# Placement in the shared SBUF arena of the scratch for the modulation products that ScalarE and GpSimd accumulate

A Trainium2 kernel in raw Bass, reviewed for correctness before it was run.

## The reference

~~~python
import math
import jax, jax.numpy as jnp
from jax import lax
import numpy as np
D_MODEL = 2048
BATCH = 1
SEQ = 128
DEPTH = 2
DEC_BATCH = 1
DEC_SEQ = 128
PAST_LEN = 128
GRID_W = 64
HEAD_DIM = 128
N_Q_HEADS = D_MODEL // HEAD_DIM
N_KV_HEADS = 4
Q_PER_KV = N_Q_HEADS // N_KV_HEADS
ATTN_WIDTH = N_Q_HEADS * HEAD_DIM
KV_WIDTH = N_KV_HEADS * HEAD_DIM
WINDOW = 128
BLOCK = 128
ROPE_BASE = 10000.0
SSD_WIDTH = 2 * D_MODEL
SSD_HEADDIM = 64
N_SSD_HEADS = SSD_WIDTH // SSD_HEADDIM
D_STATE = 128
N_SSD_GROUPS = 8
HEADS_PER_GROUP = N_SSD_HEADS // N_SSD_GROUPS
SSD_CHUNK = 128
D_CONV = 5
BC_WIDTH = N_SSD_GROUPS * D_STATE
CONV_WIDTH = SSD_WIDTH + 2 * BC_WIDTH
EPS = 1e-6
IN_SPLITS = (ATTN_WIDTH, KV_WIDTH, KV_WIDTH, ATTN_WIDTH, CONV_WIDTH, SSD_WIDTH, N_SSD_HEADS, N_SSD_HEADS, D_MODEL, D_MODEL)
IN_WIDTH = 19584
kernel_name = 'bidir_ssd_swa_hybrid_dit_step'
def split_cols(x, sizes):
    offsets = np.cumsum(np.array(sizes))[:-1].tolist()
    return jnp.split(x, offsets, axis=-1)
def rmsnorm(x, g):
    xf = x.astype(jnp.float32)
    y = xf * lax.rsqrt(jnp.mean(xf * xf, axis=-1, keepdims=True) + EPS)
    return (y * g.astype(jnp.float32)).astype(x.dtype)
def axial_rope(x):
    length = x.shape[1]
    rows = length // GRID_W
    t_row = jnp.repeat(jnp.arange(rows), GRID_W)
    t_col = jnp.tile(jnp.arange(GRID_W), rows)
    sec = HEAD_DIM // 2
    half = sec // 2
    freqs = ROPE_BASE ** (-jnp.arange(half, dtype=jnp.float32) / half)
    def rot(xs, pos):
        ang = pos.astype(jnp.float32)[:, None] * freqs[None, :]
        cos = jnp.cos(ang)[None, :, None, :]
        sin = jnp.sin(ang)[None, :, None, :]
        x1 = xs[..., :half].astype(jnp.float32)
        x2 = xs[..., half:].astype(jnp.float32)
        return jnp.concatenate([x1 * cos - x2 * sin, x2 * cos + x1 * sin], axis=-1)
    out = jnp.concatenate([rot(x[..., :sec], t_row), rot(x[..., sec:], t_col)], axis=-1)
    return out.astype(x.dtype)
def centred_conv(u, w, b):
    out = lax.conv_general_dilated(
        u, w[:, None, :].astype(u.dtype), window_strides=(1,),
        padding=[(D_CONV // 2, D_CONV // 2)],
        dimension_numbers=('NWC', 'WIO', 'NWC'),
        feature_group_count=u.shape[-1])
    return out + b.astype(u.dtype)
def mixer_inputs(x, cond, norm_g, w_mod, b_mod, w_in, conv_w, conv_b):
    shift, scale, gate = jnp.split(jax.nn.silu(cond) @ w_mod + b_mod, 3, axis=-1)
    h = rmsnorm(x, norm_g) * (1 + scale) + shift
    q, k, v, z_a, xbc, z_s, dt_f, dt_b, g_a, g_s = split_cols(h @ w_in, IN_SPLITS)
    xbc = jax.nn.silu(centred_conv(xbc, conv_w, conv_b))
    xs, b_ssm, c_ssm = split_cols(xbc, (SSD_WIDTH, BC_WIDTH, BC_WIDTH))
    bsz, length = x.shape[:2]
    q = q.reshape(bsz, length, N_Q_HEADS, HEAD_DIM)
    k = k.reshape(bsz, length, N_KV_HEADS, HEAD_DIM)
    v = v.reshape(bsz, length, N_KV_HEADS, HEAD_DIM)
    return q, k, v, z_a, xs, b_ssm, c_ssm, z_s, dt_f, dt_b, g_a, g_s, gate
def context_attention(q, k, v, sink):
    bsz, lc = q.shape[:2]
    nq = lc // BLOCK
    scale = HEAD_DIM ** -0.5
    qb = q.reshape(bsz, nq, BLOCK, N_KV_HEADS, Q_PER_KV, HEAD_DIM).transpose(1, 0, 2, 3, 4, 5)
    sink_g = sink.astype(jnp.float32).reshape(1, N_KV_HEADS, Q_PER_KV, 1, 1)
    def one_block(qblk):
        s = jnp.einsum('bqgrd,bkgd->bgrqk', qblk, k).astype(jnp.float32) * scale
        sink_col = jnp.broadcast_to(sink_g, s.shape[:-1] + (1,))
        p = jax.nn.softmax(jnp.concatenate([sink_col, s], axis=-1), axis=-1)[..., 1:]
        return jnp.einsum('bgrqk,bkgd->bqgrd', p.astype(v.dtype), v)
    o = lax.map(one_block, qb)
    return o.transpose(1, 0, 2, 3, 4, 5).reshape(bsz, lc, ATTN_WIDTH)
def latent_attention(q, k, v, kc, vc, sink):
    bsz, length = q.shape[:2]
    nb = length // BLOCK
    lc = kc.shape[1]
    scale = HEAD_DIM ** -0.5
    qb = q.reshape(bsz, nb, BLOCK, N_KV_HEADS, Q_PER_KV, HEAD_DIM)
    pad = ((0, 0), (BLOCK, BLOCK), (0, 0), (0, 0))
    kp = jnp.pad(k, pad).reshape(bsz, nb + 2, BLOCK, N_KV_HEADS, HEAD_DIM)
    vp = jnp.pad(v, pad).reshape(bsz, nb + 2, BLOCK, N_KV_HEADS, HEAD_DIM)
    kb = jnp.concatenate([kp[:, :-2], kp[:, 1:-1], kp[:, 2:]], axis=2)
    vb = jnp.concatenate([vp[:, :-2], vp[:, 1:-1], vp[:, 2:]], axis=2)
    qpos = jnp.arange(nb)[:, None] * BLOCK + jnp.arange(BLOCK)[None, :]
    kpos = jnp.arange(nb)[:, None] * BLOCK - BLOCK + jnp.arange(3 * BLOCK)[None, :]
    mask = ((jnp.abs(qpos[:, :, None] - kpos[:, None, :]) <= WINDOW)
            & (kpos[:, None, :] >= 0) & (kpos[:, None, :] < length))
    s_lat = jnp.einsum('bnqgrd,bnkgd->bngrqk', qb, kb).astype(jnp.float32) * scale
    s_lat = jnp.where(mask[None, :, None, None], s_lat, -jnp.inf)
    s_ctx = jnp.einsum('bnqgrd,bkgd->bngrqk', qb, kc).astype(jnp.float32) * scale
    sink_col = jnp.broadcast_to(sink.astype(jnp.float32).reshape(1, 1, N_KV_HEADS, Q_PER_KV, 1, 1),
                                s_ctx.shape[:-1] + (1,))
    p = jax.nn.softmax(jnp.concatenate([sink_col, s_ctx, s_lat], axis=-1), axis=-1)
    p_ctx = p[..., 1:1 + lc].astype(v.dtype)
    p_lat = p[..., 1 + lc:].astype(v.dtype)
    o = (jnp.einsum('bngrqk,bkgd->bnqgrd', p_ctx, vc)
         + jnp.einsum('bngrqk,bnkgd->bnqgrd', p_lat, vb))
    return o.reshape(bsz, length, ATTN_WIDTH)
def ssd_scan(x, dt, a, bm, cm, s0):
    f32 = jnp.float32
    bsz, length = x.shape[:2]
    nc = length // SSD_CHUNK
    g, r, q = N_SSD_GROUPS, HEADS_PER_GROUP, SSD_CHUNK
    xc = x.astype(f32).reshape(bsz, nc, q, g, r, SSD_HEADDIM)
    dtc = dt.reshape(bsz, nc, q, g, r)
    bc = bm.astype(f32).reshape(bsz, nc, q, g, D_STATE)
    cc = cm.astype(f32).reshape(bsz, nc, q, g, D_STATE)
    acs = jnp.cumsum(dtc * a.reshape(g, r), axis=2)
    acs_t = jnp.moveaxis(acs, 2, -1)
    seg = acs_t[..., :, None] - acs_t[..., None, :]
    lower = jnp.tril(jnp.ones((q, q), dtype=bool))
    decay_in = jnp.exp(jnp.where(lower, seg, -jnp.inf))
    cb = jnp.einsum('bcign,bcjgn->bcgij', cc, bc)
    xdt = xc * dtc[..., None]
    y_diag = jnp.einsum('bcgij,bcgrij,bcjgrp->bcigrp', cb, decay_in, xdt)
    acs_last = acs[:, :, -1]
    decay_to_end = jnp.exp(acs_last[:, :, None] - acs)
    chunk_states = jnp.einsum('bcjgn,bcjgr,bcjgrp->bcgrpn', bc, decay_to_end, xdt)
    chunk_decay = jnp.exp(acs_last)
    def step(s, inp):
        dec, st = inp
        return s * dec[..., None, None] + st, s
    s_init = s0.astype(f32).reshape(bsz, g, r, SSD_HEADDIM, D_STATE)
    s_final, s_starts = lax.scan(step, s_init, (jnp.moveaxis(chunk_decay, 1, 0),
                                                 jnp.moveaxis(chunk_states, 1, 0)))
    s_starts = jnp.moveaxis(s_starts, 0, 1)
    y_off = jnp.einsum('bcign,bcgrpn,bcigr->bcigrp', cc, s_starts, jnp.exp(acs))
    y = (y_diag + y_off).reshape(bsz, length, N_SSD_HEADS, SSD_HEADDIM)
    return y.astype(x.dtype), s_final.reshape(bsz, N_SSD_HEADS, SSD_HEADDIM, D_STATE).astype(x.dtype)
def ssd_branch(xs, b_ssm, c_ssm, z_s, dt_f, dt_b, s0_f, s0_b,
               a_log_f, a_log_b, dt_bias_f, dt_bias_b, d_skip, ssd_norm_g):
    bsz, length = xs.shape[:2]
    f32 = jnp.float32
    x4 = xs.reshape(bsz, length, N_SSD_HEADS, SSD_HEADDIM)
    bm = b_ssm.reshape(bsz, length, N_SSD_GROUPS, D_STATE)
    cm = c_ssm.reshape(bsz, length, N_SSD_GROUPS, D_STATE)
    dtf = jax.nn.softplus(dt_f.astype(f32) + dt_bias_f.astype(f32))
    dtb = jax.nn.softplus(dt_b.astype(f32) + dt_bias_b.astype(f32))
    a_f = -jnp.exp(a_log_f.astype(f32))
    a_b = -jnp.exp(a_log_b.astype(f32))
    y_f, s_f = ssd_scan(x4, dtf, a_f, bm, cm, s0_f)
    y_b, s_b = ssd_scan(jnp.flip(x4, 1), jnp.flip(dtb, 1), a_b, jnp.flip(bm, 1), jnp.flip(cm, 1), s0_b)
    y = y_f + jnp.flip(y_b, 1) + d_skip[:, None].astype(x4.dtype) * x4
    y = y.reshape(bsz, length, SSD_WIDTH) * jax.nn.silu(z_s)
    yg = rmsnorm(y.reshape(bsz, length, N_SSD_GROUPS, SSD_WIDTH // N_SSD_GROUPS),
                 ssd_norm_g.reshape(N_SSD_GROUPS, SSD_WIDTH // N_SSD_GROUPS))
    return yg.reshape(bsz, length, SSD_WIDTH), s_f, s_b
def merge(x, o_a, z_a, y_s, g_a, g_s, gate, w_pa, w_ps, w_out):
    branch_a = (o_a * jax.nn.silu(z_a)) @ w_pa
    branch_s = y_s @ w_ps
    merged = jax.nn.sigmoid(g_a) * branch_a + jax.nn.sigmoid(g_s) * branch_s
    return x + gate * (merged @ w_out)
def setup_inputs(seed: int = 0) -> dict:
    key = jax.random.key(seed)
    ks = jax.random.split(key, 26)
    f32 = jnp.float32
    def nrm(k, shape, scale):
        return jax.random.normal(k, shape, f32) * scale
    def dt_bias_init(k):
        dt = jnp.exp(jax.random.uniform(k, (DEPTH, N_SSD_HEADS), f32, math.log(1e-3), math.log(1e-1)))
        return dt + jnp.log(-jnp.expm1(-dt))
    return {
        'x_prompt': nrm(ks[0], (BATCH, SEQ, D_MODEL), 1.0),
        'x_sample': nrm(ks[1], (DEC_BATCH, DEC_SEQ, D_MODEL), 1.0),
        'c': nrm(ks[2], (DEC_BATCH, D_MODEL), 1.0),
        'cache_k': nrm(ks[3], (DEC_BATCH, DEPTH, PAST_LEN, N_KV_HEADS, HEAD_DIM), 1.0),
        'cache_v': nrm(ks[4], (DEC_BATCH, DEPTH, PAST_LEN, N_KV_HEADS, HEAD_DIM), 1.0),
        'state_ssm_fwd': nrm(ks[5], (DEC_BATCH, DEPTH, N_SSD_HEADS, SSD_HEADDIM, D_STATE), 0.1),
        'state_ssm_bwd': nrm(ks[6], (DEC_BATCH, DEPTH, N_SSD_HEADS, SSD_HEADDIM, D_STATE), 0.1),
        'c_ctx': nrm(ks[7], (D_MODEL,), 1.0),
        'norm_g': 1.0 + nrm(ks[8], (DEPTH, D_MODEL), 0.02),
        'w_mod': nrm(ks[9], (DEPTH, D_MODEL, 3 * D_MODEL), 0.5 * D_MODEL ** -0.5),
        'b_mod': nrm(ks[10], (DEPTH, 3 * D_MODEL), 0.02),
        'w_in': nrm(ks[11], (DEPTH, D_MODEL, IN_WIDTH), D_MODEL ** -0.5),
        'conv_w': nrm(ks[12], (DEPTH, D_CONV, CONV_WIDTH), D_CONV ** -0.5),
        'conv_b': nrm(ks[13], (DEPTH, CONV_WIDTH), 0.02),
        'attn_sink': nrm(ks[14], (DEPTH, N_Q_HEADS), 1.0),
        'a_log_fwd': jnp.log(jax.random.uniform(ks[15], (DEPTH, N_SSD_HEADS), f32, 1.0, 16.0)),
        'a_log_bwd': jnp.log(jax.random.uniform(ks[16], (DEPTH, N_SSD_HEADS), f32, 1.0, 16.0)),
        'dt_bias_fwd': dt_bias_init(ks[17]),
        'dt_bias_bwd': dt_bias_init(ks[18]),
        'd_skip': 1.0 + nrm(ks[19], (DEPTH, N_SSD_HEADS), 0.02),
        'ssd_norm_g': 1.0 + nrm(ks[20], (DEPTH, SSD_WIDTH), 0.02),
        'w_pa': nrm(ks[21], (DEPTH, ATTN_WIDTH, D_MODEL), ATTN_WIDTH ** -0.5),
        'w_ps': nrm(ks[22], (DEPTH, SSD_WIDTH, D_MODEL), SSD_WIDTH ** -0.5),
        'w_out': nrm(ks[23], (DEPTH, D_MODEL, D_MODEL), D_MODEL ** -0.5),
        'final_norm_g': 1.0 + nrm(ks[24], (D_MODEL,), 0.02),
    }
def reference(x_prompt, x_sample, c, cache_k, cache_v, state_ssm_fwd, state_ssm_bwd, c_ctx,
              norm_g, w_mod, b_mod, w_in, conv_w, conv_b, attn_sink, a_log_fwd, a_log_bwd,
              dt_bias_fwd, dt_bias_bwd, d_skip, ssd_norm_g, w_pa, w_ps, w_out, final_norm_g):
    xp = x_prompt
    xl = x_sample
    bsz_p = x_prompt.shape[0]
    new_k, new_v, new_sf, new_sb = [], [], [], []
    for l in range(DEPTH):
        q, k, v, z_a, xs, b_ssm, c_ssm, z_s, dt_f, dt_b, g_a, g_s, gate = mixer_inputs(
            xp, c_ctx[None, None, :], norm_g[l], w_mod[l], b_mod[l], w_in[l], conv_w[l], conv_b[l])
        o_a = context_attention(q, k, v, attn_sink[l])
        zero_state = jnp.zeros((bsz_p, N_SSD_HEADS, SSD_HEADDIM, D_STATE), xp.dtype)
        y_s, s_f, s_b = ssd_branch(xs, b_ssm, c_ssm, z_s, dt_f, dt_b, zero_state, zero_state,
                                   a_log_fwd[l], a_log_bwd[l], dt_bias_fwd[l], dt_bias_bwd[l],
                                   d_skip[l], ssd_norm_g[l])
        xp = merge(xp, o_a, z_a, y_s, g_a, g_s, gate, w_pa[l], w_ps[l], w_out[l])
        new_k.append(k)
        new_v.append(v)
        new_sf.append(s_f)
        new_sb.append(s_b)
        q, k, v, z_a, xs, b_ssm, c_ssm, z_s, dt_f, dt_b, g_a, g_s, gate = mixer_inputs(
            xl, c[:, None, :], norm_g[l], w_mod[l], b_mod[l], w_in[l], conv_w[l], conv_b[l])
        o_a = latent_attention(axial_rope(q), axial_rope(k), v, cache_k[:, l], cache_v[:, l], attn_sink[l])
        y_s, _, _ = ssd_branch(xs, b_ssm, c_ssm, z_s, dt_f, dt_b, state_ssm_fwd[:, l], state_ssm_bwd[:, l],
                               a_log_fwd[l], a_log_bwd[l], dt_bias_fwd[l], dt_bias_bwd[l],
                               d_skip[l], ssd_norm_g[l])
        xl = merge(xl, o_a, z_a, y_s, g_a, g_s, gate, w_pa[l], w_ps[l], w_out[l])
    y_prompt = rmsnorm(xp, final_norm_g)
    y_sample = rmsnorm(xl, final_norm_g)
    new_cache_k = jnp.stack(new_k, axis=1)
    new_cache_v = jnp.stack(new_v, axis=1)
    new_state_ssm_fwd = jnp.stack(new_sf, axis=1)
    new_state_ssm_bwd = jnp.stack(new_sb, axis=1)
    return (y_prompt, y_sample, new_cache_k, new_cache_v, new_state_ssm_fwd, new_state_ssm_bwd)
_drawn_inputs = setup_inputs
def setup_inputs(seed=0):
    import zlib
    import numpy as np
    out = dict(_drawn_inputs(seed))
    spreads = {}
    factors = {'cache_k': 5.659,
     'cache_v': 4.789,
     'attn_sink': 8.0,
     'd_skip': 8.0,
     'ssd_norm_g': 8.0,
     'final_norm_g': 2.823}
    for name, (base, spread) in spreads.items():
        noise = np.random.default_rng([zlib.crc32(name.encode()), seed]).standard_normal(out[name].shape)
        drawn = base * np.exp(spread * noise) if base else spread * noise
        out[name] = __import__('jax').numpy.asarray(drawn.astype(out[name].dtype))
    for name, factor in factors.items():
        out[name] = (out[name] * factor).astype(out[name].dtype)
    return out
~~~

## The kernel before

This version failed with a data race:

~~~text
RaceCondition: Single-core race (core 0)
WRITE(arena) without proper synchronization with prior op READ(arena) that updates st_out_b to 128, but this WRITE only waited on st_out_b >= 112. The prior op is SDMA packets on SWDGE queue 0 (qPoolDynamic) engines 0,1,2,3,4,5,6,7,8,9,10,11,12,13,14,15 (#48 on engine 0).
Prior Instruction I-30515 :  PL DMACopy out=[dt.float32@out_state_b_out_set+458752:[[128, 128], [16384, 4], [1, 128]]] in=[dt.float32@arena_set+5888:[[9472, 128], [128, 4], [1, 128]]] queue=qPoolDynamic mode=Copy oob_is_err=True cce_op=AluOpType.bypass single_packet=False ant_dge_precooked=False  update:S[st_out_b]+=16
Current Instruction I-21752 : ACT Activation wait:S[raw_loaded1]>=640 out=[dt.float32@arena_set+6144:[[9472, 128], [1, 1024]]] in=[dt.float32@raw_set+1024:[[5120, 128], [1, 1024]], 0, dt.float32@cond_set+33:[[512, 128], [1, 1]], 0] func=ActivationFunctionType.Copy  update:S[mod_mul]++1
~~~

Parts that the change does not touch are left out, as marked.

~~~python
from contextlib import ExitStack
import concourse.bass as bass
from concourse import mybir
F32 = mybir.dt.float32
F32R = mybir.dt.float32r
ACT = mybir.ActivationFunctionType
ALU = mybir.AluOpType
AX_X = mybir.AxisListType.X
P = 128
D_MODEL = 2048
DEPTH = 2
TOK = 128
HEAD_DIM = 128
N_Q = 16
N_KV = 4
KV_WIDTH = N_KV * HEAD_DIM
SSD_WIDTH = 2 * D_MODEL
HP = 64
NH = SSD_WIDTH // HP
NG = 8
HG = NH // NG
D_STATE = 128
BC_WIDTH = NG * D_STATE
D_CONV = 5
EPS = 1e-6
SCALE = HEAD_DIM ** -0.5
N = 512
KT = D_MODEL // P
IN_SPLITS = (D_MODEL, KV_WIDTH, KV_WIDTH, D_MODEL, SSD_WIDTH + 2 * BC_WIDTH, SSD_WIDTH, 2 * NH, D_MODEL, D_MODEL)
C_Q, C_K, C_V, C_ZA, C_XBC, C_ZS, C_DT, C_GA, C_GS = [sum(IN_SPLITS[:i]) for i in range(9)]
C_BC = C_XBC + SSD_WIDTH
B_K, B_V, B_ZA, B_XBC, B_BC, B_ZS = [c // N for c in (C_K, C_V, C_ZA, C_XBC, C_BC, C_ZS)]
B_GA = C_DT // N
B_GS = B_GA + D_MODEL // N
IN_WIDTH = sum(IN_SPLITS)
PH_DT = 0
PH_BC = PH_DT + 1
PH_SSD = PH_BC + 4
PH_PS = PH_SSD + 2 * NG
PH_KV = PH_PS + 4 * 3
PH_Q = PH_KV + 2
PH_PA = PH_Q + 8
PH_OUT = PH_PA + 8
CHUNKS = PH_OUT + 4
U_BC = 0
U_SSD = U_BC + 2
U_PS = U_SSD + NG
U_KV = U_PS + 4
U_Q = U_KV + 1
U_PA = U_Q + 4
U_OUT = U_PA + 4
USES = U_OUT + 2
PHASES = 9
NQ = 17
K_ID, K_U, K_L, K_COS, K_SIN, K_MOD, K_SEL, K_WIDTH = 0, 128, 256, 384, 512, 640, 648, 712
SLOTS = 5
RING = 4
MOD_N = 1024
FIRST = 4
MOD_CHUNKS = tuple((layer, col) for layer in range(DEPTH) for col in range(6))
GROUP_TILES = 4 * KT
FILLERS = 10 * KT
Z_SLOTS = 16
# ... lines 64 to 83 left out
RAW_TILES = raw_tiles()
def added(m):
    return m - GROUP_TILES if m < FILLERS else m - GROUP_TILES - KT
AHEAD = 2
# ... lines 88 to 103 left out
Z_RUN, Z_LOAD = z_tiles()
# ... lines 105 to 113 left out
LOAD_OF_HALF, LOAD_OF_TILE = raw_order()
HOLDS = dict([(n, ("half", i)) for i, n in enumerate(LOAD_OF_HALF)] + [(n, ("tile", i)) for i, n in LOAD_OF_TILE.items()])
# ... lines 116 to 151 left out
def layout(inputs):
# ... lines 153 to 161 left out
    for name in ("w_ps", "w_pa", "w_out"):
        given[name] = halves(given[name])
    shift, scale, gate = [w_mod[:, :, i * D_MODEL:(i + 1) * D_MODEL].reshape(DEPTH, D_MODEL, -1, n) for i, n in enumerate((N, N, MOD_N))]
    columns = np.concatenate([np.concatenate([shift, scale], axis=3), gate], axis=2)
    given["w_mod"] = columns.reshape(DEPTH, KT, P, 6, MOD_N).transpose(0, 3, 1, 2, 4)
    given["cst"] = constants()
    return given
def build(nc, a, o):
    with ExitStack() as ctx:
        def sb(name, shape, dt=F32):
            return ctx.enter_context(nc.sbuf_tensor(name, shape, dt))
        def sem(name):
            return ctx.enter_context(nc.semaphore(name))
        x_dram = nc.dram_tensor("x_scratch", (2, TOK, D_MODEL), F32).ap()
        gate_dram = nc.dram_tensor("gate_scratch", (2, D_MODEL), F32).ap()
        hT_h = sb("hT_h", [P, KT, 256], F32R)
        hT_l = sb("hT_l", [P, KT, 256], F32R)
        with nc.sbuf_tensor("Zt", [P, Z_SLOTS, MOD_N], F32) as place:
            Zt = place
        Z = sb("Z", [P, 2, 32, 256], F32R)
        yT_h, yT_l = Z[:, 0], Z[:, 1]
        aT_h, aT_l = Z[:, 0, 0:16], Z[:, 0, 16:32]
        mT_h, mT_l = Z[:, 1, 0:16], Z[:, 1, 16:32]
        raw = sb("raw", [P, SLOTS, 2 * N])
        w_h = sb("w_h", [P, 4, 2, N], F32R)
        w_l = sb("w_l", [P, 4, 2, N], F32R)
        X = sb("X", [P, 4096])
        x2 = X[:].rearrange("p (s n) -> p s n", s=2)
        xc = X[:, 0:1024]
        xt = X[:, 1024:2048].rearrange("p (s n) -> p s n", s=2)
        y = X[:, 2048:3072].rearrange("p (s n) -> p s n", s=2)
        zs = X[:, 3072:4096].rearrange("p (s n) -> p s n", s=2)
        arena = sb("arena", [P, 9472])
        used_to = [0]
        def part(n, at=None):
            at = used_to[0] if at is None else at
            used_to[0] = at + n
            assert used_to[0] <= 9472
            return arena[:, at:at + n]
        BCX = part(4352, 0).rearrange("p (t n) -> p t n", n=256)
        BC = BCX[:, 1:17]
        E = [part(512).rearrange("p (d s n) -> p d s n", d=2, s=2) for _ in range(2)]
        xw = part(1024).rearrange("p (d n) -> p d n", d=2)
        ST = part(1024).rearrange("p (d n) -> p d n", d=2)
        yo = part(512)
        yo_b = part(512)
        stload = part(1024).rearrange("p (d t n) -> p d t n", d=2, t=4)
        E += [stload[:, i].rearrange("p t n -> p (t n)").rearrange("p (d s n) -> p d s n", d=2, s=2) for i in range(2)]
        def CB(q):
            return BC[:, q, :].rearrange("p (s n) -> p s n", s=2)
        def CBm(q):
            return BCX[:, q:q + 2, :].rearrange("p d (s n) -> p d s n", s=2)
        def Bt(q):
            return BC[:, NG + q, 0:P]
        h32 = [part(1024, 1024 * i) for i in range(4)]
        sq_dump = part(512, 512)
        rows = part(512, 4096).rearrange("p (t n) -> p t n", t=4)
        arow, dtb = [part(2 * NH) for _ in range(2)]
        xT = part(4096, 5376)
        xn = part(4096, 5376).rearrange("p (s n) -> p s n", s=2)
        dtz, dte, dtu, dtd, dtv, dtT = [part(256, 5376 + 256 * i) for i in range(6)]
        kT = part(1536, 0).rearrange("p (g b n) -> p g b n", g=4, b=3)
        vA = part(1536).rearrange("p (b n) -> p b n", b=3)
        qt = part(1024).rearrange("p (s n) -> p s n", s=2)
        qT = part(1024).rearrange("p (s h n) -> p s h n", s=2, h=4)
        Pc = part(512).rearrange("p (h n) -> p h n", h=4)
        Pl = part(1024).rearrange("p (h n) -> p h n", h=4)
        kraw = Pc.rearrange("p h n -> p (h n)")
        PT = part(1536).rearrange("p (b n) -> p b n", b=3)
        rtmp = PT[:, 0]
        zaT = part(1024)
        sg = part(1024, 8448).rearrange("p (s n) -> p s n", s=2)
        m32 = part(1024, 0).rearrange("p (s n) -> p s n", s=2)
        gb = [part(1024, 1024 + 1024 * i).rearrange("p (s n) -> p s n", s=2) for i in range(2)]
        xch = [part(1024, 3072 + 1024 * i).rearrange("p (s n) -> p s n", s=2) for i in range(2)]
        fng = part(2048, 5376)
        sel32 = part(NH, 4864)
        modg = part(512, 0).rearrange("p (t n) -> p t n", t=2)
        gbias = part(512).rearrange("p (t n) -> p t n", t=2)
        cst = sb("cst", [P, K_SEL])
        ident, Umat, Lmat = cst[:, K_ID:K_ID + P], cst[:, K_U:K_U + P], cst[:, K_L:K_L + P]
        one = cst[0:P, K_U + P - 1:K_U + P]
        sel = sb("sel", [P, NH], F32R)
        cond = sb("cond", [P, KT, 32])
        ones2 = sb("ones2", [P, 2, 32])
        modcol = sb("modcol", [P, DEPTH, 3, KT])
        modsb = sb("modsb", [P, 256])
        chw = sb("chw", [P, 320])
        sink = sb("sink", [P, N_Q])
        mcol = sb("mcol", [P, 2, 2, KT])
        SA = sb("SA", [P, NQ, NH])
        H = sb("H", [P, 2, 2, P], F32R)
        half_exp = sb("half_exp", [P, 2])
        ss = sb("ss", [P, 2])
        ssx = sb("ssx", [P, 2, 4])
        rstd = sb("rstd", [P, 2])
        sm = sb("sm", [P, 6, 8])
        PM = ctx.enter_context(nc.psum_tensor("PM", [P, 4, 512], F32))
        A = ctx.enter_context(nc.psum_tensor("A", [P, 4, 512], F32))
        raw_loaded = [sem(f"raw_loaded{i}") for i in range(SLOTS)]
        z_loaded = [sem(f"z_loaded{i}") for i in range(Z_SLOTS)]
        mod_used = sem("mod_used")
        mod_mul = sem("mod_mul")
        mod_add = [sem("mod_add_dve"), sem("mod_add_pool")]
        hi_ready = sem("hi_ready")
        lo_ready = sem("lo_ready")
        w_used = sem("w_used")
        bank_free = [sem("bank_free0"), sem("bank_free1")]
        phase_done = {e: sem(f"phase_done_{e}") for e in ("pe", "act", "dve", "pool")}
        wait_passed = sem("wait_passed")
        act_chain, dve_chain, pool_chain = sem("act_chain"), sem("dve_chain"), sem("pool_chain")
        S = {}
        def s_(name):
            if name not in S:
                S[name] = sem(name)
            return S[name]
        me = [None]
        DMA = 16
        CR = 0
        ONE = 0
        block = ctx.enter_context(nc.Block())
        def m_banks(q):
            return PM[:, 2:4, :] if isinstance(q, int) and q == 3 else A[:, 0:2, :]
        def slot_free(sp, n):
            if n >= SLOTS:
                kind, i = HOLDS[n - SLOTS]
                if kind == "half":
                    sp.wait_ge(lo_ready, i + 1)
                else:
                    sp.wait_ge(mod_add[0], added(i) + 1)
                    sp.wait_ge(mod_mul, added(i) + 1)
        def half_loaded(eng, k):
            n = LOAD_OF_HALF[k]
            eng.wait_ge(raw_loaded[n % SLOTS], (n // SLOTS + 1) * DMA)
        def half_raw(k, n):
            return raw[:, LOAD_OF_HALF[k] % SLOTS, 0:2 * n].rearrange("p (t n) -> p t n", t=2)
        def hi_half(act, c, i, n=N):
            k = K(c, i)
            half_loaded(act, k)
            if k >= RING:
                act.wait_ge(w_used, k - RING + 1)
            act.activation(w_h[:, k % RING, :, 0:n], half_raw(k, n), ACT.Copy).then_inc(hi_ready, 1)
        def lo_half(dve, c, i, n=N):
            k = K(c, i)
            dve.wait_ge(hi_ready, k + 1)
            dve.tensor_tensor(w_l[:, k % RING, :, 0:n], half_raw(k, n),
                              w_h[:, k % RING, :, 0:n].bitcast(F32), ALU.subtract).then_inc(lo_ready, 1)
        def mm_half(pe, c, i, kind, banks, hi, lo, last=7):
            k, last_kt = K(c, i), 2 * last + 1
            def tok_out(s):
                return banks[:, s, :]
            def ch_out(t):
                return banks[:, t // 2, (t % 2) * 256:(t % 2 + 1) * 256]
            tiles = 1 if kind == "dt" else 4
            mm = None
            pe.wait_ge(hi_ready, k + 1)
            for kk in range(2):
                kt, wh = 2 * i + kk, w_h[:, k % RING, kk, :]
                if kind == "tok":
                    for s in range(2):
                        tk = slice(s * TOK, (s + 1) * TOK)
                        pe.matmul(tok_out(s), hi[:, kt, tk], wh, start=kt == 0, stop=False, skip_group_check=True)
                        pe.matmul(tok_out(s), lo[:, kt, tk], wh, start=False, stop=False, skip_group_check=True)
                else:
                    for t in range(tiles):
                        cs = slice(t * P, (t + 1) * P)
                        pe.matmul(ch_out(t), wh[:, cs], hi[:, kt], start=kt == 0 and t % 2 == 0, stop=False, skip_group_check=True)
                        pe.matmul(ch_out(t), wh[:, cs], lo[:, kt], start=False, stop=False, skip_group_check=True)
            pe.wait_ge(lo_ready, k + 1)
            for kk in range(2):
                kt, wl = 2 * i + kk, w_l[:, k % RING, kk, :]
                if kind == "tok":
                    for s in range(2):
                        mm = pe.matmul(tok_out(s), hi[:, kt, s * TOK:(s + 1) * TOK], wl, start=False, stop=kt == last_kt,
                                       skip_group_check=True)
                else:
                    for t in range(tiles):
                        mm = pe.matmul(ch_out(t), wl[:, t * P:(t + 1) * P], hi[:, kt], start=False, stop=kt == last_kt,
                                       skip_group_check=True)
            mm.then_inc(w_used, 1)
        def mod_tile(pe, m):
            q, kt = divmod(m, KT)
            if kt == 0:
                pe.wait_ge(s_("mod_evac"), q)
                if q in (2, 3):
                    pe.wait_ge(s_("modsb_read"), q)
            turn = m // Z_SLOTS if m < GROUP_TILES else (m - FILLERS) // 8 + 4
            pe.wait_ge(z_loaded[z_slot(m)], (turn + 1) * DMA)
            held = Zt[:, z_slot(m), :]
            for j in range(4):
                mm = pe.matmul(A[32 * j:32 * j + 32, 3, 0:256], cond[:, kt, :],
                               held[:, j * 256:(j + 1) * 256], start=kt == 0, stop=kt == KT - 1, skip_group_check=True)
            mm.then_inc(mod_used, 1)
        def mod_sums(q, s):
            if q in (4, 5, 11):
                at = 1024 + (q == 5) * 2048 + s * MOD_N
                return arena[:, at:at + MOD_N]
            if q == 9:
                return arena[:, 5376 + s * MOD_N:5376 + (s + 1) * MOD_N]
            return Zt[:, {6: (8, 9), 7: (12, 13), 8: (11, 15)}[q][s], :]
        def mod_product(m):
            q, n = m // KT, added(m) % 2
            if m % KT == 0:
                return mod_sums(q, 1)
            if q in (4, 5, 11):
                return arena[:, 5120 + n * MOD_N:5120 + (n + 1) * MOD_N]
            if q in (6, 7):
                return Zt[:, (10, 14)[n], :]
            at = (7424, 1024)[n]
            return arena[:, at:at + MOD_N]
        def tile_landed(eng, m):
            n = LOAD_OF_TILE[m]
            eng.wait_ge(raw_loaded[n % SLOTS], (n // SLOTS + 1) * DMA)
            return raw[:, n % SLOTS, :]
        def tile_mul(act, m):
            if added(m) >= 2:
                act.wait_ge(mod_add[1], added(m) - 1)
            act.activation(mod_product(m), tile_landed(act, m), ACT.Copy, scale=cond[:, m % KT, 1:2]).then_inc(mod_mul, 1)
        def tile_add(pool, m):
            wait_alone(pool, mod_mul, added(m) + 1)
            if m % KT == 0:
                pool.sem_inc(mod_add[1], 1)
                return
            wait_alone(pool, mod_add[1], added(m))
            acc = mod_sums(m // KT, 1)
            pool.tensor_tensor(acc, acc, mod_product(m), ALU.add).then_inc(mod_add[1], 1)
        def tile_mul_add(dve, m):
            q, kt = divmod(m, KT)
            acc = mod_sums(q, 0)
            if kt == 0:
                dve.tensor_scalar(acc, tile_landed(dve, m), cond[:, 0, 0:1], None, ALU.mult).then_inc(mod_add[0], 1)
                return
            dve.wait_ge(mod_add[0], added(m))
            dve.scalar_tensor_tensor(out=acc, in0=tile_landed(dve, m), scalar=cond[:, kt, 0:1], in1=acc,
                                     op0=ALU.mult, op1=ALU.add).then_inc(mod_add[0], 1)
        def mod_sum(pe, q):
            pe.wait_ge(s_("mod_evac"), q)
            for s in range(2):
                pe.wait_ge(mod_add[s], added(KT * q + KT - 1) + 1)
            for s in range(2):
                for j in range(4):
                    mm = pe.matmul(A[32 * j:32 * j + 32, 3, 0:256], ones2[:, s, :], mod_sums(q, s)[:, j * 256:(j + 1) * 256],
                                   start=s == 0, stop=s == 1, skip_group_check=True)
            mm.then_inc(s_("mod_summed"), 1)
        def mod_evac(act, q):
            if q < 4 or q == 10:
                act.wait_ge(mod_used, KT * (min(q, 4) + 1))
            else:
                act.wait_ge(s_("mod_summed"), q - 3 - (q == 11))
            act.wait_ge(s_("modsb_read"), q)
            act.activation(modsb[:], A[:, 3, 0:256], ACT.Copy).then_inc(s_("mod_evac"), 1)
        def cols_out(q):
            return A[:, 0, 0:16] if q == 0 else A[:, 3, 256:272] if q < 4 else A[:, 2, 0:16]
        def mod_cols(pe, q):
            pe.wait_ge(s_("mod_evac"), q + 1)
            pe.wait_ge(s_("modsb_read"), q)
            for c in range(2):
                mm = pe.matmul(cols_out(q)[:, c * 8:(c + 1) * 8], modsb[:, c * P:(c + 1) * P], cst[:, K_MOD:K_MOD + 8],
                               start=c == 0, stop=True, skip_group_check=True)
            mm.then_inc(s_("mod_cols"), 1)
        def mod_scale(dve, ch, q, cols_done):
            layer, g = MOD_CHUNKS[q]
            dve.wait_ge(s_("mod_cols"), cols_done)
            ks = slice(4 * g, 4 * g + 4)
            for w in range(2):
                ins = dve.tensor_tensor(mcol[:, :, w, ks].rearrange("p s (j c) -> p c j s", c=2),
                                        cols_out(q).rearrange("p (c w j s) -> p w c j s", c=2, w=2, s=2)[:, w],
                                        modcol[:, layer, w, ks].rearrange("p (j c) -> p c j", c=2)
                                        .unsqueeze(3).to_broadcast([P, 2, 2, 2]), ALU.add)
            ins.then_inc(s_("modsb_read"), 1)
            dve.wait_ge(s_("modsb_read"), q + 1)
            ch.link(dve.scalar_tensor_tensor(out=mcol[:, :, 1, ks], in0=mcol[:, :, 1, ks], scalar=1.0,
                                             in1=modcol[:, layer, 2, ks].unsqueeze(1).to_broadcast([P, 2, 4]),
                                             op0=ALU.add, op1=ALU.mult))
            ch.wait()
        def mod_gate(dve, q, half, layer):
            dve.wait_ge(s_("mod_evac"), q + 1)
            dve.wait_ge(s_("gbias_loaded"), (layer + 1) * 8 * DMA)
            dve.tensor_tensor(modg[:, half], modsb[:], gbias[:, half], ALU.add).then_inc(s_("modsb_read"), 1)
        def bank_wait(pe, par, use):
            pe.wait_ge(bank_free[par], use + 1)
        def chunk_done(eng, c, n=8):
            eng.wait_ge(w_used, K(c, n - 1) + 1)
        def wait_alone(eng, semaphore, value):
            eng.wait_ge(semaphore, value)
            eng.sem_inc(wait_passed, 1)
        def end_phase(eng):
            eng.drain().then_inc(phase_done[me[0]], 1)
        def after_phase(eng, L, idx):
            for e, semaphore in phase_done.items():
                if e != me[0]:
                    wait_alone(eng, semaphore, L * PHASES + idx + 1)
        def span(start, n):
            return slice(start, start + n) if isinstance(start, int) else bass.ds(start, n)
        def taps(j, tile):
            return chw[:, j * 48 + tile:j * 48 + tile + 1]
        def pair(par):
            return PM[:, 2 * par:2 * par + 2, :]
        def bc_banks(k):
            return (pair(1), pair(0), A[:, 1:3, :], pair(1))[k]
        def psum_sub(banks, t):
            return banks[:, t // 2, (t % 2) * 256:(t % 2 + 1) * 256].rearrange("p (s n) -> p s n", s=2)
        def x_banks(q):
            return (pair(1), pair(0), A[:, 1:3, :], pair(0))[q]
        @block.sync
        def _(sp):
            at = [0]
            def load(src):
                n = at[0]
                at[0] += 1
                slot_free(sp, n)
                sp.dma_start(raw[:, n % SLOTS, 0:src.shape[-1]], src).then_inc(raw_loaded[n % SLOTS], DMA)
            def mod_words(m):
                L, col = MOD_CHUNKS[m // KT]
                return a["w_mod"][L, col, m % KT]
            def tile_to_z(m):
                if KT <= m < GROUP_TILES:
                    sp.wait_ge(mod_used, m - Z_SLOTS + 1)
                if FILLERS <= m < FILLERS + 8:
                    chunk_done(sp, PH_PA + 7)
                if m >= FILLERS + 8:
                    sp.wait_ge(mod_used, GROUP_TILES + m - FILLERS - 8 + 1)
                sp.dma_start(Zt[:, z_slot(m), :], mod_words(m)).then_inc(z_loaded[z_slot(m)], DMA)
            def half(L, c, i, w, block):
                load(w[L, block, i])
                k = K(c, i)
                if k in RAW_TILES:
                    load(mod_words(RAW_TILES[k]))
                for m in Z_LOAD.get(k, ()):
                    tile_to_z(m)
            def chunk(L, c, w, block, halves=8):
                for i in range(halves):
                    half(L, c, i, w, block)
            sp.dma_start(cst[:], a["cst"][:, 0:K_SEL]).then_inc(s_("const_loaded"), DMA)
            for m in range(KT):
                tile_to_z(m)
            for L in range(DEPTH):
                base = L * CHUNKS
                for g in range(4):
                    for i in (2 * g, 2 * g + 1):
                        half(L, base + PH_DT, i, a["w_dt"], 0)
                    for j in range(3):
                        for i in (2 * g, 2 * g + 1):
                            half(L, base + PH_BC + j, i, a["w_in"], B_BC + j)
                chunk(L, base + PH_BC + 3, a["w_in"], B_BC + 3)
                for g in range(NG):
                    chunk(L, base + PH_SSD + g * 2, a["w_in"], B_XBC + g)
                    chunk(L, base + PH_SSD + g * 2 + 1, a["w_in"], B_ZS + g)
                for j in range(4):
                    chunk(L, base + PH_PS + j * 3, a["w_in"], B_GS + j)
                    chunk(L, base + PH_PS + j * 3 + 1, a["w_ps"], j, halves=16)
                chunk(L, base + PH_KV, a["w_in"], B_K)
                chunk(L, base + PH_KV + 1, a["w_in"], B_V)
                for g in range(4):
                    chunk(L, base + PH_Q + g * 2, a["w_in"], g)
                    chunk(L, base + PH_Q + g * 2 + 1, a["w_in"], B_ZA + g)
                for j in range(4):
                    chunk(L, base + PH_PA + j * 2, a["w_in"], B_GA + j)
                    chunk(L, base + PH_PA + j * 2 + 1, a["w_pa"], j)
                for j in range(4):
                    chunk(L, base + PH_OUT + j, a["w_out"], j)
            for t in range(2):
                cs = slice(768 * t, 768 * (t + 1))
                sp.wait_ge(s_("y_dve"), t + 1)
                sp.dma_start(o["y_prompt"][0][:, cs], x2[:, 0, cs]).then_inc(s_("y_out"), DMA)
                sp.wait_ge(s_("y_act"), t + 1)
                sp.dma_start(o["y_sample"][0][:, cs], x2[:, 1, cs]).then_inc(s_("y_out"), DMA)
            sp.wait_ge(s_("y_dve"), 3)
            sp.dma_start(o["y_prompt"][0][:, 3 * N:4 * N], x2[:, 0, 3 * N:4 * N]).then_inc(s_("y_out"), DMA)
            sp.dma_start(o["y_sample"][0][:, 3 * N:4 * N], x2[:, 1, 3 * N:4 * N]).then_inc(s_("y_out"), DMA)
        @block.tensor
        def _(pe):
            me[0] = "pe"
            def halves(c, kind, par, use, hi, lo, steps, first=0, n_halves=8):
                bank_wait(pe, par, use)
                for i in range(n_halves):
                    mm_half(pe, c, i, kind, pair(par), hi, lo, last=n_halves - 1)
                    for step in steps.get(first + i, ()):
                        step()
            def transpose(out, in_):
                return pe.transpose(out, in_, ident[0:in_.shape[0], 0:in_.shape[0]])
            def fp32(out, lhsT, rhs, start, stop=True):
                return pe.matmul(out, lhsT, rhs, start=start, stop=stop, skip_group_check=True)
            pe.wait_ge(s_("const_loaded"), DMA)
            pe.wait_ge(s_("c_loaded"), 2 * DMA)
            transpose(A[:, 0, 0:32], rows[0:32, 2]).then_inc(s_("c_T"), 1)
            pe.wait_ge(s_("mod_rows_loaded"), 4 * DMA)
            transpose(A[:, 1, 0:96], rows[0:96, 3]).then_inc(s_("mod_rows_T"), 1)
            end_phase(pe)
            pe.wait_ge(s_("cond_ready"), 1)
            def layer(L, more):
                base, ub = L * CHUNKS, L * USES
                def rows_T():
                    pe.wait_ge(s_("rows_loaded"), (L + 1) * 4 * DMA)
                    if L == 0:
                        pe.wait_ge(s_("modsb_read"), 4)
                    else:
                        pe.wait_ge(s_("mod_evac"), 11)
                    transpose(A[:, 3, 0:120], rows[0:120, 0])
                    transpose(A[:, 3, 120:240], rows[0:120, 1])
                    transpose(A[:, 3, 240:320], rows[0:80, 2]).then_inc(s_("rows_T"), 1)
                def x_T(q):
                    pe.wait_ge(s_("xn_ready"), L * 4 + q + 1)
                    if L == 0 and q == 2:
                        pe.wait_ge(s_("modcol_ready"), 1)
                    if L == 0 and q == 3:
# ... lines 568 to 765 left out
                def q_scores(g):
                    G = L * 4 + g
# ... lines 768 to 774 left out
                def scores(g):
                    G = L * 4 + g
# ... lines 777 to 786 left out
                def attn_steps(q):
                    G = L * 4 + q
# ... lines 789 to 862 left out
        def _(act):
            me[0] = "act"
            ch = Chain(act, act_chain)
            F = ACT
# ... lines 867 to 897 left out
            def layer(L, more):
# ... lines 899 to 990 left out
                def exp(q, h):
                    G = L * NG + q
# ... lines 993 to 1123 left out
                def attn_steps(q):
                    G = L * 4 + q
# ... lines 1126 to 1190 left out
        def _(dve):
# ... lines 1192 to 1259 left out
            def layer(L, more):
# ... lines 1261 to 1412 left out
                def add_y(q):
                    G = L * NG + q
# ... lines 1415 to 1505 left out
                def q_rope(g):
                    G = L * 4 + g
# ... lines 1508 to 1514 left out
                def maxima(g):
                    G = L * 4 + g
# ... lines 1517 to 1528 left out
                def normalize(g):
                    G = L * 4 + g
# ... lines 1531 to 1537 left out
                def attn_steps(q):
                    G = L * 4 + q
# ... lines 1540 to 1569 left out
                def merge(q):
                    G = L * 4 + q
# ... lines 1572 to 1626 left out
        def _(pool):
# ... lines 1628 to 1648 left out
            def layer(L, more):
# ... lines 1650 to 1674 left out
                def ssd_group(q):
                    G = L * NG + q
# ... lines 1677 to 1705 left out
                for half in range(2):
                    for j in range(4):
                        col = 2 * D_MODEL + half * MOD_N + j * 256
                        pool.dma_start(gbias[32 * j:32 * j + 2, half], a["b_mod"][L, col:col + 256].unsqueeze(0).to_broadcast([2, 256]))\
                            .then_inc(s_("gbias_loaded"), DMA)
# ... lines 1711 to 1714 left out
                for half in range(2):
                    wait_alone(pool, s_("modsb_read"), (4 if L == 0 else 10) + half + 1)
                    for j in range(4):
                        pool.dma_start(gate_dram[:, half * MOD_N + j * 256:half * MOD_N + (j + 1) * 256], modg[32 * j:32 * j + 2, half])\
                            .then_inc(s_("gate_stored"), DMA)
                wait_alone(pool, s_("gate_stored"), (L + 1) * 8 * DMA)
# ... lines 1721 to 1776 left out
_INS = ["x_prompt", "x_sample", "c", "cache_k", "cache_v", "state_ssm_fwd", "state_ssm_bwd", "c_ctx", "norm_g", "w_mod",
        "b_mod", "w_in", "conv_w", "conv_b", "attn_sink", "a_log_fwd", "a_log_bwd", "dt_bias_fwd", "dt_bias_bwd", "d_skip",
        "ssd_norm_g", "w_pa", "w_ps", "w_out", "final_norm_g"]
_OUTS = [("y_prompt", (1, TOK, D_MODEL)), ("y_sample", (1, TOK, D_MODEL)),
         ("k_out", (1, DEPTH, TOK, N_KV, HEAD_DIM)), ("v_out", (1, DEPTH, TOK, N_KV, HEAD_DIM)),
         ("state_f_out", (1, DEPTH, NH, HP, D_STATE)), ("state_b_out", (1, DEPTH, NH, HP, D_STATE))]
def kernel(**inputs):
# ... lines 1784 to 1789 left out
    for name in _INS + ["w_dt", "cst"]:
        v = np.ascontiguousarray(inputs[name])
        arrays[f"in_{name}"] = v
        a[name] = nc.dram_tensor(f"in_{name}", v.shape, F32, kind="ExternalInput").ap()
    o = {n: nc.dram_tensor(f"out_{n}", s, F32, kind="ExternalOutput").ap() for n, s in _OUTS}
# ... lines 1795 to 1798 left out
~~~

## The change

Part of the modulation product is accumulated on the side while the projections run: VectorE sums one half of the terms, and ScalarE multiplies tiles that GpSimd adds into a second sum. ScalarE's two alternating product buffers for chunks 4, 5 and 11 live in `arena` during the SSD output projection. The change moves that pair from columns 5120..7168 to 6400..8448. They then avoid the columns from which the last group's SSD state is still being stored, and stay below the `sg` buffer at 8448.

~~~diff
--- before.py
+++ after.py
@@ -363,9 +363,9 @@
             q, n = m // KT, added(m) % 2
             if m % KT == 0:
                 return mod_sums(q, 1)
             if q in (4, 5, 11):
-                return arena[:, 5120 + n * MOD_N:5120 + (n + 1) * MOD_N]
+                return arena[:, 6400 + n * MOD_N:6400 + (n + 1) * MOD_N]
             if q in (6, 7):
                 return Zt[:, (10, 14)[n], :]
             at = (7424, 1024)[n]
             return arena[:, at:at + MOD_N]
~~~

## The check

The check is the build for the chip, then a run in the instruction-level simulator with its race detector on. The run must end, and the outputs must be finite and agree with the reference within bounds. The ways it can end:

A. it passes
B. a data race: two accesses to the same memory (SBUF, PSUM or DRAM) that nothing orders, a PSUM bank conflict among them
C. a semaphore race: a wait that different increments can meet, or an increment or clear that is not ordered with a wait and can change what the wait sees
D. deadlock or hang: instructions wait on each other for ever, whether the build finds the cycle, the simulator stops, or the run times out
E. NaN or inf turns up in an output or on the way
F. wrong values: finite, but they differ from the reference by more than the check allows
G. a read of memory that was never written or still holds another tile's data, or an access out of bounds
H. the build refuses the kernel: no space, an operand or instruction that the hardware rules do not allow, or a check of the builder such as low-precision accumulation
I. the chip stops the program with an error

## The review, before the run

**Arena map, counted from the `part` calls**
- `BCX` 0..4352, `E[0]` and `E[1]` 4352..5376, `xw` 5376..6400.
- `ST` 6400..7424, `yo` 7424..7936, `yo_b` 7936..8448, `stload` and `sg` 8448..9472.

The reported DMA reads from 5888, which is `xw[:, 1]`, and ends at 6400. The new buffers are 6400..7424 for n=0 and 7424..8448 for n=1. They cover `ST`, `yo` and `yo_b` exactly and leave `xw` entirely. The forward state store is not shown. By symmetry it reads `xw[:, 0]`, 5376..5888, which is also outside.

**When the first writes happen.** The old failure waited for `raw_loaded1>=640`, which is load 39*5+1 = 196. With one earlier raw tile (m=64), 195 halves precede it, so tile 65 comes with half k=194. The PS phase starts at half 8+32+128 = 168, so this is its local half 26. The first `w_ps` chunk occupies local halves 8..23.

**`ST` readers (PE).** ScalarE's write of m=64 goes to `mod_sums(4,1)`, columns 2048..3072. That range includes `CB(7)` at 2048..2304, and the old run did not flag it. PE's `ST` reads for group 7 are likely ordered as well. Old buffer n=1 also covered 6400..7168, though the detector names only one conflict.

**`yo` and `yo_b` readers.** `add_y` for group 7 must finish before `yT`, which the first `w_ps` chunk consumes. `tile_landed` waits on a load that SP issued after `lo_ready` for a half near k=190. That VectorE work comes after `add_y(7)` in its stream. `hi_half` also waits for `w_used, k - RING + 1`, about 191 at k=194. Closed, on the visible waits.

**`sg`.** The buffers end at 8448 and `sg` starts there, so they do not overlap. The sums for q=4 and q=5 end at 5120.

**Later users.** The KV and Q buffers `Pl` (5632..6656), `PT` (6656..8192) and `zaT` (8192..9216) now overlap the products. One tile per two halves puts m=95 near local half 86 of 96. `mod_sum` waits for both `mod_add` counts, then come `mod_evac`, `mod_gate` and the gate store. `modg` and `gbias` occupy 0..1024, under `kT`, so that chain must end before KV writes. `kraw` (5120..5632) no longer overlaps.

**Alternation counts.** For `added(m) >= 2`, ScalarE waits for `mod_add[1] >= added(m)-1`, which covers the buffer's previous GpSimd reader. Chunk 11 repeats this in layer 1. Shape, dtype and bounds are unchanged (8448 <= 9472), and the arithmetic is the same.

**Doubtful: the GpSimd increment at a chunk start.** At m=80 `tile_add` waits only for `mod_mul` and then does `pool.sem_inc(mod_add[1], 1)`. It does not wait for m=79's add. The Trainium skill's page "PSUM — Partial Sum Buffer" says a sequencer-only increment is no completion signal. ScalarE's wait for 16 at m=81 could in principle be met by that increment. Both increments come from one engine and tiles arrive two halves apart, so it probably goes unreported.

**Least trusted: the product buffers for q=8 and q=9, `(7424, 1024)[n]`.** The old run stopped before reaching them. Columns 1024..2048 overlap `vA[:, 0]` at 1536..2048. If ScalarE has not observed the end of that buffer's use by the time it writes there, this is the same kind of fault again. The lines that would settle it are not shown. GpSimd may have waited for that, and its `mod_add[1]` increments would carry that to ScalarE.

The edit closes the reported conflict and opens none that is visible.

Chances: A 56%, B 27%, C 6%, D 3%, E 1%, F 4%, G 1%, H 1%, I 1%.

Forecast: A

## The result

The version failed with a semaphore race.

~~~text
SemaphoreRace: Activation (I-21901) waits for semaphore $124 mod_add_pool >= 16, which can be met by Pool (I-30617) (incremented it to 16) and also by Pool (I-30620) (incremented it to 17): on hardware the wait may pass after either.
~~~

## The repair

A later version passed the same check. Against the failing version:

~~~diff
--- before.py
+++ after.py
@@ -373,22 +373,23 @@
             n = LOAD_OF_TILE[m]
             eng.wait_ge(raw_loaded[n % SLOTS], (n // SLOTS + 1) * DMA)
             return raw[:, n % SLOTS, :]
         def tile_mul(act, m):
             if added(m) >= 2:
                 act.wait_ge(mod_add[1], added(m) - 1)
             act.activation(mod_product(m), tile_landed(act, m), ACT.Copy, scale=cond[:, m % KT, 1:2]).then_inc(mod_mul, 1)
         def tile_add(pool, m):
             wait_alone(pool, mod_mul, added(m) + 1)
+            if added(m):
+                wait_alone(pool, mod_add[1], added(m))
             if m % KT == 0:
                 pool.sem_inc(mod_add[1], 1)
                 return
-            wait_alone(pool, mod_add[1], added(m))
             acc = mod_sums(m // KT, 1)
             pool.tensor_tensor(acc, acc, mod_product(m), ALU.add).then_inc(mod_add[1], 1)
         def tile_mul_add(dve, m):
             q, kt = divmod(m, KT)
             acc = mod_sums(q, 0)
             if kt == 0:
                 dve.tensor_scalar(acc, tile_landed(dve, m), cond[:, 0, 0:1], None, ALU.mult).then_inc(mod_add[0], 1)
                 return
             dve.wait_ge(mod_add[0], added(m))
~~~

## Which parts matter

Each of these was run through the same check:

- only the part of the repair at lines 382 to 382 (from `if m % KT == 0:`) of the failing version: passed the check
- only the part of the repair at lines 385 to 385 (from `wait_alone(pool, mod_add[1], added(m))`) of the failing version: failed with a data race ("RaceCondition: Single-core race (core 0) / READ(arena) without proper synchronization with prior op WRITE(arena) which is Pool instruction #112, but this READ is only synchronized with Pool instructions through #103. / Prior Instruction I-30545 :  PL TensorTensor out=[dt.float32@arena_set+2048:[[9472, 128], [1, 1024]]] in=[dt.float32@arena_set+2048:[[9472, 128], [1, 1024]], dt.float32@arena_set+7424:[[9472, 128], [1, 1024]]] op=AluOpType.add  update:S[mod_add_pool]++1")

## Why

**The fault.** `tile_add` on GpSimd has two paths.

- An ordinary tile runs `wait_alone(pool, mod_add[1], added(m))` before its add, so its increment can only follow the previous one.
- A tile that starts a chunk takes the early return. It waits only for `mod_mul`, then runs `pool.sem_inc(mod_add[1], 1)`. Nothing there waits for the previous tile's add.

**The counts.** `GROUP_TILES` is 64 and `KT` is 16, so `added(64)=0`, `added(79)=15`, `added(80)=16` and `added(81)=17`.

- m=64 raises `mod_add[1]` to 1, and each following add raises it by one.
- m=79 waits for 15, and its `tensor_tensor` makes 16 when it completes.
- m=80 waits for `mod_mul >= 17`. ScalarE's product for m=80 needed only `mod_add[1] >= 15`, so this can be satisfied while m=79's add is running.
- The `sem_inc` of m=80 is therefore unordered against m=79's completion increment. In program order the two give 16 and 17, but either may land first.
- ScalarE's multiply for m=81 waits for `added(m) - 1`, which is 16.

That matches the message: `mod_add_pool >= 16` can be met by the increment to 16 or by the increment to 17. The instruction numbers fit as well. I-30617 is three before I-30620, and m=80 places a wait and a `wait_passed` increment ahead of its `sem_inc`.

**What the ambiguity exposes.**

- m=81 writes product buffer n=1, because 17 is odd. Its previous reader is m=79's add, because 15 is odd. m=80's product goes straight to `mod_sums(5, 1)`. An early pass lets ScalarE overwrite columns 7424..8448 while GpSimd reads them.
- `mod_sum` for q=4 waits for `added(79) + 1`, also 16. PE could read the sum before its last term is in. The tool stopped at ScalarE's wait first, so no run above reports this one.
- The chunk starts m=80, 112 and 144 share the pattern.

The address edit did not create this. `tile_add` and `tile_mul` are untouched by it. The previous version stopped at the arena race, on ScalarE's I-21752, before this wait at I-21901 was reported.

**The repair.** The lines that matter are `if added(m):` and `wait_alone(pool, mod_add[1], added(m))`, placed before the `m % KT == 0` test. m=80 now waits for 16 before it raises the count, so 16 can only mean that m=79's add has completed. This is a real ordering, not a way of silencing the checker. It covers the `mod_sum` wait and every later chunk start. The guard skips m=64, which has no predecessor.

The run with only this part passed, so it is enough for this check. Deleting the old wait below the early return is tidying, since the new one already covers those tiles. Deleting it without the new one failed with a data race. The message does not print the reader. By the code it is GpSimd's next add, which then reads `acc` without waiting for the previous add's write, so the checker seems not to accept program order on GpSimd as an ordering.

**Not settled.** How often the increments would land out of order on a chip was not run.

## On a chip

A run on a chip could go wrong, though probably seldom. The skill page on PSUM says a sequencer-only semaphore operation waits for earlier instructions only to be dispatched, so the `sem_inc` can fire while m=79's add is in flight, and ScalarE may overwrite a product being read or PE may read an incomplete sum. That rests on the page and the code; the timing was not run.

## The review in hindsight

The review found the cause and then set it aside. It wrote that m=80 "does not wait for m=79's add" and that "ScalarE's wait for 16 at m=81 could in principle be met by that increment". That is the reported wait with the reported value, yet letter C received 6%.

The step that went wrong is "Both increments come from one engine and tiles arrive two halves apart, so it probably goes unreported." It assumed that the checker accepts same-engine program order and likely timing as ordering. Two sentences earlier the review had cited the rule that a sequencer-only increment is no completion signal, which removes the first ground. The visible code argued against it too: every other path through `tile_add` waits on `mod_add[1]` before incrementing it, although all those increments also come from GpSimd. Only the early return skips that wait. Following the count 16 to its users would also have led to `mod_sum` for q=4, a second wait with the same ambiguity.

The place named as least trusted, the buffers for q=8 and q=9, proved clean: the run with only the wait added before the test passed with those addresses unchanged. The judgement that the address edit cures the reported arena conflict held.

## What to carry to other kernels

When one counter is raised both by an engine instruction on completion and by a bare `sem_inc`, check that the bare increment comes behind a wait or an explicit drain that covers every earlier count. Sharing an engine does not order a bare increment behind an earlier instruction's completion increment, and a gap in time is not an ordering that the checker credits. Look hardest at early returns and first-trip branches, which may skip the wait that the ordinary path has. After a change that clears one race, read the synchronization past the old stopping point as if it were new, because the run that stopped early did not show it clean.
